# A change to a kernel

A Trainium2 kernel in Tile. Each change is traced through the code before it is run; then its result is given, and at the end why.

## The inputs

From the reference program:

~~~python
D_MODEL = 1024
BATCH = 1
SEQ = 256
DEPTH = 2
HG_HEADS = 4
HG_DK = 128
HG_DV = 128
HG_WIDTH = HG_HEADS * HG_DV
HG_CHUNK = 64
DA_HEADS = 4
DA_HEAD_DIM = 64
DA_V_DIM = 2 * DA_HEAD_DIM
DA_WIDTH = DA_HEADS * DA_V_DIM
Q_BLOCK = 128
D_FF = 2816
N_EXPERTS = 8
TOP_K = 2
D_FF_EXPERT = 3584
N_DENSE = (DEPTH + 1) // 2
N_MOE = DEPTH // 2
ADA_CHUNKS = 6
EPS = 1e-6
IN_SIZES = (HG_HEADS * HG_DK, HG_HEADS * HG_DK, HG_WIDTH, HG_WIDTH,
            DA_HEADS * 2 * DA_HEAD_DIM, DA_HEADS * 2 * DA_HEAD_DIM, DA_WIDTH,
            D_MODEL, D_MODEL)
D_IN = sum(IN_SIZES)
kernel_name = "hybrid_hgrn2_diffattn_moe_adaln"
_drawn_inputs = setup_inputs
def setup_inputs(seed: int = 0) -> dict:
    key = jax.random.key(seed)
    ks = jax.random.split(key, 24)
    f32 = jnp.float32
    D = D_MODEL
    def nrm(k, shape, scale):
        return jax.random.normal(k, shape, f32) * scale
    def gain(k, shape):
        return 1.0 + 0.05 * jax.random.normal(k, shape, f32)
    return {
        "x": nrm(ks[0], (BATCH, SEQ, D), 1.0),
        "c": nrm(ks[1], (BATCH, D), 1.0),
        "ada_w": nrm(ks[2], (DEPTH, D, ADA_CHUNKS * D), 0.5 * D ** -0.5),
        "ada_b": nrm(ks[3], (DEPTH, ADA_CHUNKS * D), 0.02),
        "norm_mix_g": gain(ks[4], (DEPTH, D)),
        "norm_ffn_g": gain(ks[5], (DEPTH, D)),
        "w_in": nrm(ks[6], (DEPTH, D, D_IN), D ** -0.5),
        "hgrn_lb_logits": nrm(ks[7], (DEPTH, HG_HEADS * HG_DK), 0.5),
        "hgrn_norm_g": gain(ks[8], (DEPTH, HG_DV)),
        "da_qnorm_g": gain(ks[9], (DEPTH, DA_HEAD_DIM)),
        "da_knorm_g": gain(ks[10], (DEPTH, DA_HEAD_DIM)),
        "da_lambda": nrm(ks[11], (DEPTH, 4, DA_HEAD_DIM), 0.1),
        "da_subln_g": gain(ks[12], (DEPTH, DA_V_DIM)),
        "w_branch_a": nrm(ks[13], (DEPTH, HG_WIDTH, D), HG_WIDTH ** -0.5),
        "w_branch_b": nrm(ks[14], (DEPTH, DA_WIDTH, D), DA_WIDTH ** -0.5),
        "w_out": nrm(ks[15], (DEPTH, D, D), D ** -0.5),
        "ffn_w1": nrm(ks[16], (N_DENSE, D, D_FF), D ** -0.5),
        "ffn_w3": nrm(ks[17], (N_DENSE, D, D_FF), D ** -0.5),
        "ffn_w2": nrm(ks[18], (N_DENSE, D_FF, D), D_FF ** -0.5),
        "moe_router": nrm(ks[19], (N_MOE, D, N_EXPERTS), D ** -0.5),
        "moe_w1": nrm(ks[20], (N_MOE, N_EXPERTS, D, D_FF_EXPERT), D ** -0.5),
        "moe_w3": nrm(ks[21], (N_MOE, N_EXPERTS, D, D_FF_EXPERT), D ** -0.5),
        "moe_w2": nrm(ks[22], (N_MOE, N_EXPERTS, D_FF_EXPERT, D), D_FF_EXPERT ** -0.5),
    }
def setup_inputs(seed=0):
    import zlib
    import numpy as np
    out = dict(_drawn_inputs(seed))
    spreads = {}
    factors = {'hgrn_norm_g': 4.492,
     'da_qnorm_g': 5.262,
     'da_knorm_g': 4.406,
     'da_lambda': 2.669,
     'da_subln_g': 4.607}
    for name, (base, spread) in spreads.items():
        noise = np.random.default_rng([zlib.crc32(name.encode()), seed]).standard_normal(out[name].shape)
        drawn = base * np.exp(spread * noise) if base else spread * noise
        out[name] = __import__('jax').numpy.asarray(drawn.astype(out[name].dtype))
    for name, factor in factors.items():
        out[name] = (out[name] * factor).astype(out[name].dtype)
    return out
~~~

## The kernel

This version passes the check below. Parts that the changes do not touch are left out, as marked.

~~~python
import math
from contextlib import ExitStack, contextmanager
import concourse.bass as bass
import concourse.tile as tile
from concourse import mybir
from concourse._compat import with_exitstack
F32 = mybir.dt.float32
F32R = mybir.dt.float32r
U8 = mybir.dt.uint8
U32 = mybir.dt.uint32
I32 = mybir.dt.int32
AF = mybir.ActivationFunctionType
ALU = mybir.AluOpType
AX = mybir.AxisListType
P = 128
D = 1024
S = 256
NT = S // P
KD = D // P
DEPTH = 2
HEADS = 4
HD = 64
DFF = 2816
DFE = 3584
NE = 8
EPS = 1e-6
LEVELS = (1, 2, 4, 8, 16, 32, 64)
C_HQ, C_HF, C_HI, C_HG, C_DQ, C_DK, C_DV, C_GA, C_GB = 0, 512, 1024, 1536, 2048, 2560, 3072, 3584, 4608
R_MIX, R_FFN, R_LB, R_QN, R_KN, R_SUB, R_HN, R_ALL = 0, 16, 32, 40, 42, 44, 46, 48
RAW_BUFS, SPLIT_BUFS, MM_BUFS, MS_BUFS = 6, 4, 3, 2
SLOTS = {"mix": {"r": 7, "a": 6, "g": 4}, "ffn": {"r": 12}, "moe": {"r": 8, "a": 6, "g": 4}}
@with_exitstack
def hybrid_trunk(ctx: ExitStack, tc: tile.TileContext, x, c, ada_w, ada_b, norm_mix_g, norm_ffn_g, w_in, lb_logits,
# ... lines 34 to 38 left out
    PSUM = bass.MemoryType.PSUM
    const = ctx.enter_context(tc.tile_pool(name="const", bufs=1))
    keep = ctx.enter_context(tc.tile_pool(name="keep", bufs=2))
    hp = ctx.enter_context(tc.tile_pool(name="hp", bufs=4))
    rawp = ctx.enter_context(tc.tile_pool(name="rawp", bufs=RAW_BUFS))
    splp = ctx.enter_context(tc.tile_pool(name="splp", bufs=SPLIT_BUFS))
    mmp = ctx.enter_context(tc.tile_pool(name="mmp", bufs=MM_BUFS, space=PSUM))
    msp = ctx.enter_context(tc.tile_pool(name="msp", bufs=MS_BUFS, space=PSUM))
    atp = ctx.enter_context(tc.tile_pool(name="atp", bufs=7 - MM_BUFS - MS_BUFS, space=PSUM))
    adp = ctx.enter_context(tc.tile_pool(name="adp", bufs=1, space=PSUM))
    uid = [0]
    def nm(s):
        uid[0] += 1
        return f"{s}_{uid[0]}"
    def w4(name, dt=F32, tag="r"):
        if tag == "h":
            return hp.tile([P, 1024], dt, tag="h", name=nm(name))
        return phase[0].tile([P, 1024], dt, tag=tag, name=nm(name), bufs=SLOTS[phase[1]][tag])
    def mm():
        return mmp.tile([P, 512], F32, tag="mm", name=nm("mm"))
    def ms():
        return msp.tile([P, 512], F32, tag="ms", name=nm("ms"))
    phase = [None, None]
    def at():
        return atp.tile([P, 512], F32, tag="at", name=nm("at"))
    def small(shape, name, dt=F32, bufs=None, pool=None):
        return (pool or phase[0]).tile(shape, dt, tag=name, name=nm(name), **({"bufs": bufs} if bufs else {}))
    @contextmanager
    def new_phase(name):
        with tc.tile_pool(name=nm(name), bufs=2) as pool:
            phase[:] = [pool, name]
            yield
    fillers = []
    filling = [0, 1]
    def load(src, **dims):
        raw = rawp.tile([P, 2048], F32, tag="raw", name=nm("raw"))
        if dims:
            n = src.shape[1] * src.shape[2]
            nc.sync.dma_start(raw[:, :n].rearrange("p (k f) -> p k f", **dims), src)
        else:
            nc.sync.dma_start(raw, src)
        return raw
    def fill():
        filling[0] += 1
        if fillers and filling[0] % filling[1] == 0:
            fillers.pop(0)()
    def split(r):
        dims = list(r.shape[1:])
        n = 1
        for d in dims:
            n *= d
        wh = splp.tile([P, 1024], F32R, tag="wh", name=nm("wh"))[:, :n]
        wl = splp.tile([P, 1024], F32R, tag="wl", name=nm("wl"))[:, :n]
        if len(dims) == 2:
            wh, wl = (q.rearrange("p (a b) -> p a b", a=dims[0]) for q in (wh, wl))
        s_.activation(wh, r, AF.Copy)
        v_.tensor_tensor(wl, r, wh.bitcast(F32), op=ALU.subtract)
        return wh, wl
    def cols_src(w, k0, c0, nk, ncols):
        return w[k0 * P:(k0 + nk) * P, c0:c0 + ncols].rearrange("(k p) f -> p k f", p=P)
    def three(ps, xh, xl, wh, wl, first, last, x_is_moving):
        for i, (a, b) in enumerate(((xh, wh), (xh, wl), (xl, wh))):
            lhs, rhs = (b, a) if x_is_moving else (a, b)
            t_.matmul(ps, lhsT=lhs, rhs=rhs, start=first and i == 0, stop=last and i == 2)
    xT = [const.tile([P, 4, S], F32, name=f"xT{h}") for h in range(2)]
    ident = const.tile([P, P], F32, name="ident")
    cT = const.tile([P, KD], F32, name="cT")
# ... lines 106 to 112 left out
    rows = const.tile([R_ALL, P], F32, name="rows")
# ... lines 114 to 121 left out
    ones = const.tile([P, P], F32, name="ones")
    v_.memset(ones, 1.0)
    mhalf = const.tile([P, 16], F32, name="mhalf")
    v_.memset(mhalf, -0.5)
    cs = const.tile([P, KD], F32, name="cs")
    s_.activation(cs, cT, AF.Silu)
    csr = const.tile([P, KD, 32], F32, name="csr")
    v_.tensor_copy(csr, cs.unsqueeze(2).broadcast_to((P, KD, 32)))
    def ada_steps(l, r):
        got = {}
        wv = ada_w[l].rearrange("(p k) f -> k p f", k=KD)
        def first():
            got["bias"] = adb = small([P, 512], "adb", pool=keep, bufs=1)
            nc.sync.dma_start(adb, ada_b[l, r * 2048:(r + 1) * 2048].rearrange("(q f) -> q f", q=4).unsqueeze(1)
                              .broadcast_to((4, 32, 512)))
            got["ps"] = adp.tile([P, 512], F32, tag="ada", name=nm("ada"))
        def step(k):
# ... lines 139 to 144 left out
            if k == KD - 1:
                row = small([P, 512], "row", pool=keep, bufs=1)
                v_.tensor_tensor(row, got["ps"], got["bias"], op=ALU.add)
                ps = ms()
                for j in range(4):
                    t_.transpose(ps[:, j * P:(j + 1) * P], row[:, j * P:(j + 1) * P], ident)
                col = const.tile([P, 4, 4], F32, name=nm("col"))
                v_.tensor_copy(col, ps.rearrange("p (j q r) -> p q j r", j=4, r=32)[:, :, :, 0])
                got["row"], got["col"] = row, col.rearrange("p q j -> p (q j)")
        return [lambda k=k: step(k) for k in range(KD)], got
    def to_bcast(row, q0, name):
        b = w4(name, tag="a")
        for i in range(2):
            q = q0 + i
            ps = ms()
            t_.matmul(ps, lhsT=ones[32 * q:32 * q + 1, :], rhs=row[32 * q:32 * q + 1, :], start=True, stop=True)
            s_.activation(b[:, i * 512:(i + 1) * 512], ps, AF.Copy)
        return b
    def rstd(dst, sq, n, width):
        v_.tensor_scalar(dst, sq, 1.0 / n, EPS, op0=ALU.mult, op1=ALU.add)
        g_.tensor_tensor(dst, dst, mhalf[:, :width], op=ALU.pow)
    def new_sum():
        return small([P, S], "sumsq", pool=keep)
    def add_square(acc, k):
        sq = small([P, S], "sqk", pool=keep) if k else acc
        s_.activation(sq, xT[k // 4][:, k % 4, :], AF.Square)
        if k:
            v_.tensor_tensor(acc, acc, sq, op=ALU.add)
    def norm_T(acc, gain, sc, sh, want_split):
        gm = small([P, KD], "gm", pool=keep)
        v_.scalar_tensor_tensor(gm, sc, 1.0, gain, op0=ALU.add, op1=ALU.mult)
        ps = ms()
        for t in range(NT):
            t_.matmul(ps[:, t:t + 1], lhsT=acc[:, t * P:(t + 1) * P], rhs=ones[:, 0:1], start=True, stop=True)
        r = small([P, NT], "r", pool=keep)
        rstd(r, ps[:, :NT], D, NT)
        diag = small([P, NT, P], "diag", pool=keep, bufs=1)
        rb = ms()
        for t in range(NT):
            v_.tensor_scalar(diag[:, t, :], ident, r[:, t:t + 1], None, op0=ALU.mult)
            t_.matmul(rb[:, t * P:(t + 1) * P], lhsT=ones, rhs=diag[:, t, :], start=True, stop=True)
        vs, hs, ls = [], [], []
        for h in range(2):
# ... lines 188 to 194 left out
            for i in range(4):
# ... lines 196 to 202 left out
                else:
                    s_.activation(val, val, AF.Identity, bias=sh[:, k:k + 1])
        return (hs, ls) if want_split else vs
    def proj_T(w, c0, xh, xl, nk, evac, ncols):
        cw = 512 if nk == 4 else 256
# ... lines 208 to 226 left out
    def proj_N(w, c0, xh, xl, evac):
        ps = [mm() for _ in range(NT)]
        for k0 in range(0, KD, 4):
            raw = load(cols_src(w, k0, c0, 4, 512), k=4)
            fill()
            for h in range(2):
                wh, wl = split(raw[:, h * 1024:(h + 1) * 1024])
                for t in range(NT):
                    tok = slice(t * P, (t + 1) * P)
                    for k in range(2):
                        kk = k0 + 2 * h + k
                        fs = slice(k * 512, (k + 1) * 512)
                        three(ps[t], xh[kk // 4][:, kk % 4, tok], xl[kk // 4][:, kk % 4, tok], wh[:, fs], wl[:, fs],
                              kk == 0, kk == KD - 1, False)
                    if k0 and h:
                        evac(t, ps[t])
    def residual_T(gate):
        acc = new_sum()
        def evac(g, ps):
            xk = xT[g // 4][:, g % 4, :]
            v_.scalar_tensor_tensor(xk, ps, gate()[:, g:g + 1], xk, op0=ALU.mult, op1=ALU.add)
            add_square(acc, g)
        return acc, evac
    for t in range(NT):
        for j in range(2):
            ps = ms()
            for k in range(4):
                t_.transpose(ps[:, k * P:(k + 1) * P], x_in[t][:, (j * 4 + k) * P:(j * 4 + k + 1) * P], ident)
# ... lines 255 to 262 left out
    pcol = const.tile([P, R_ALL], F32, name="pcol")
    pps = ms()
    t_.transpose(pps[:, :R_ALL], rows, ident[:R_ALL, :R_ALL])
    v_.tensor_copy(pcol, pps[:, :R_ALL])
# ... lines 267 to 272 left out
    lsum = const.tile([P, 2 * DEPTH], F32, name="lsum")
    v_.tensor_reduce(lsum, lprod, axis=AX.X, op=ALU.add)
    lexp = const.tile([P, 2 * DEPTH], F32, name="lexp")
    s_.activation(lexp, lsum, AF.Exp)
    for l in range(DEPTH):
        lam = const.tile([P, 1], F32, name=f"lam{l}")
# ... lines 279 to 282 left out
    lmx = const.tile([P, 4], F32, name="lmx")
    v_.tensor_tensor(lmx, lb0, lb1, op=ALU.max)
    lex = const.tile([P, 2, 4], F32, name="lex")
# ... lines 286 to 288 left out
    lse = const.tile([P, 4], F32, name="lse")
    v_.tensor_tensor(lse, lex[:, 0, :], lex[:, 1, :], op=ALU.add)
    v_.reciprocal(lse, lse)
    lbp = const.tile([P, 2, 4], F32, name="lbp")
    for i in range(2):
        v_.tensor_tensor(lbp[:, i, :], lex[:, i, :], lse, op=ALU.mult)
    gain_q = const.tile([P, DEPTH], F32, name="gain_q")
    v_.tensor_scalar(gain_q, pcol[:, R_QN:R_QN + 2], HD ** -0.5, None, op0=ALU.mult)
    gain_s = const.tile([P, DEPTH], F32, name="gain_s")
# ... lines 298 to 300 left out
    def heads(t):
        return t.rearrange("p (h t) -> p h t", h=HEADS)
    def to_branch(nat, gain, tag, psum):
        hi = heads(w4("oh", F32R, tag))
        lo = heads(w4("ol", F32R, tag))
        for hh in range(2):
# ... lines 307 to 313 left out
            v_.scalar_tensor_tensor(lv_, ps, gain, hv_.bitcast(F32), op0=ALU.mult, op1=ALU.subtract)
        return [hi], [lo]
    def head_rms(src, n, width, name):
        sq = small([P, 512], "sq")
        s_.activation(sq, src, AF.Square)
        ss = small([P, n], name + "s")
        v_.tensor_reduce(ss, sq.rearrange("p (n w) -> p n w", n=n), axis=AX.X, op=ALU.add)
        r = small([P, n], name + "r")
        rstd(r, ss, width, n)
        return r
    def mixer(l, hT):
        xh, xl = hT
        W = w_in[l]
# ... lines 327 to 333 left out
        def ev_f(g, ps):
            s_.activation(f[:, g, :], ps, AF.Sigmoid)
            s_.activation(kq[:, g, :], ps, AF.Sigmoid, scale=-1.0)
            if l > 0:
                v_.tensor_scalar(f[:, g, :], f[:, g, :], lbp[:, 0, g:g + 1], lbp[:, 1, g:g + 1], op0=ALU.mult, op1=ALU.add)
                v_.tensor_scalar(kq[:, g, :], kq[:, g, :], lbp[:, 0, g:g + 1], None, op0=ALU.mult)
# ... lines 340 to 347 left out
            def ev_qk(t, ps, nat=nat):
                r = head_rms(ps, 8, HD, "a")
                v_.tensor_tensor(nat[:, t, :].rearrange("p (n w) -> p n w", n=8), ps.rearrange("p (n w) -> p n w", n=8),
                                 r.unsqueeze(2).broadcast_to((P, 8, HD)), op=ALU.mult)
# ... lines 352 to 354 left out
        def pairs(t, H):
            return t.rearrange("p h t -> p (h t)").rearrange("p (g two w) -> p g two w", two=2, w=H)
        def gram(H, li):
            ps = ms()
            for i in range(NT):
                for h in range(HEADS):
                    at_ = (i * HEADS + h) * HD
                    rhs = q[:, h, i * P:(i + 1) * P].rearrange("p (g two w) -> p g two w", two=2, w=H)[:, :, 1, :]
                    t_.matmul(ps[:, at_:at_ + HD].rearrange("p (g w) -> p g w", w=H), lhsT=kq[:, h, i * P:(i + 1) * P],
                              rhs=rhs, start=True, stop=True)
            dst = sc.rearrange("p i h (g two w) -> p (i h) g two w", two=2, w=H)[:, :, :, 1, :]
            v_.copy_predicated(dst, levels[:, li, :].rearrange("p (g w) -> p g w", w=H).unsqueeze(1).broadcast_to(dst.shape),
                               ps.rearrange("p (n g w) -> p n g w", n=NT * HEADS, w=H))
        for i in range(NT):
            ps = ms()
            tok = slice(i * P, (i + 1) * P)
            for h in range(HEADS):
# ... lines 372 to 378 left out
        for li, H in enumerate(LEVELS):
# ... lines 380 to 385 left out
            if H < LEVELS[-1]:
# ... lines 387 to 389 left out
                used += n
        ps = ms()
        for h in range(HEADS):
            t_.matmul(ps[:, h * P:(h + 1) * P], lhsT=kq[:, h, :P], rhs=q[:, h, P:], start=True, stop=True)
# ... lines 394 to 398 left out
        def ev_hg(t, ps):
            s_.activation(hg[:, t, :], ps, AF.Tanh, scale=0.5)
            v_.scalar_tensor_tensor(hg[:, t, :], hg[:, t, :], 1.0, ps, op0=ALU.add, op1=ALU.mult)
        proj_N(W, C_HG, xh, xl, ev_hg)
        oh = w4("oh").rearrange("p (t f) -> p t f", t=NT)
        for i in range(NT):
            ps = ms()
            for h in range(HEADS):
                hs = slice(h * P, (h + 1) * P)
# ... lines 408 to 415 left out
        v_.tensor_scalar(gain_h, pcol[:, R_HN + l:R_HN + l + 1], 0.5, None, op0=ALU.mult)
        oa = to_branch([oh[:, t, :] for t in range(NT)], gain_h, "r", ms)
        qkT = []
        for nat, gain in zip(qk_n, (gain_q[:, l:l + 1], pcol[:, R_KN + l:R_KN + l + 1])):
            tt = heads(w4("qkT", tag="a"))
            for hh in range(2):
                ps = at()
                for i in range(2):
                    for t in range(NT):
                        t_.transpose(ps[:, i * S + t * P:i * S + (t + 1) * P], nat[:, t, (hh * 2 + i) * P:(hh * 2 + i + 1) * P], ident)
                s_.activation(tt[:, hh * 2:hh * 2 + 2, :].rearrange("p h t -> p (h t)"), ps, AF.Copy, scale=gain)
            qkT.append(tt)
        qT, kT = qkT
        od = w4("od", tag="a").rearrange("p (t f) -> p t f", t=NT)
        for bq in range(NT):
            nk = (bq + 1) * P
            po = ms()
            for hp in range(HEADS // 2):
                pr = small([P, 2, 2, S], "pr")
                for cc in range(2):
                    ps = at().rearrange("p (h s) -> p h s", h=2)[:, :, :nk]
                    rows_ = slice(cc * HD, (cc + 1) * HD)
                    for i in range(2):
                        h = hp * 2 + i
                        t_.matmul(ps[:, i, :], lhsT=qT[rows_, h, bq * P:(bq + 1) * P], rhs=kT[rows_, h, :nk],
                                  start=True, stop=True)
                    v_.tensor_tensor(pr[:, cc, :, :nk], ps, alibi[:, hp * 2:hp * 2 + 2, S - nk:], op=ALU.add)
                mx = small([P, 2, 2], "mx")
                v_.tensor_reduce(mx, pr[:, :, :, :nk], axis=AX.X, op=ALU.max, negate=True)
                sums = small([P, 2, 2], "sums")
                for cc in range(2):
                    for i in range(2):
                        s_.activation(pr[:, cc, i, :nk], pr[:, cc, i, :nk], AF.Exp, bias=mx[:, cc, i:i + 1],
                                      accum_out=sums[:, cc, i:i + 1])
                rc = small([P, 2, 2], "rc")
                v_.reciprocal(rc, sums)
                v_.tensor_scalar(rc[:, 1, :], rc[:, 1, :], lams[l], None, op0=ALU.mult)
                for i in range(2):
                    h = hp * 2 + i
                    w = pr[:, 0, i, :nk]
                    v_.tensor_scalar(pr[:, 1, i, :nk], pr[:, 1, i, :nk], rc[:, 1, i:i + 1], None, op0=ALU.mult)
                    v_.scalar_tensor_tensor(w, w, rc[:, 0, i:i + 1], pr[:, 1, i, :nk], op0=ALU.mult, op1=ALU.subtract)
                    pt = at()
                    for t in range(bq + 1):
                        t_.transpose(pt[:, t * P:(t + 1) * P], pr[:, 0, i, t * P:(t + 1) * P], ident)
                    wT = small([P, S], "wT")
                    s_.activation(wT[:, :nk], pt[:, :nk], AF.Copy)
                    for t in range(bq + 1):
                        t_.matmul(po[:, h * P:(h + 1) * P], lhsT=wT[:, t * P:(t + 1) * P], rhs=dv[:, t, h * P:(h + 1) * P],
                                  start=t == 0, stop=t == bq)
            r = head_rms(po, HEADS, P, "h")
            v_.tensor_tensor(od[:, bq, :].rearrange("p (h f) -> p h f", h=HEADS), po.rearrange("p (h f) -> p h f", h=HEADS),
                             r.unsqueeze(2).broadcast_to((P, HEADS, P)), op=ALU.mult)
        ob = to_branch([od[:, t, :] for t in range(NT)], gain_s[:, l:l + 1], "a", at)
        gates = []
        for c0 in (C_GA, C_GB):
            parts = []
            for i in range(2):
                gt = heads(w4("gt", tag="g"))
                proj_T(W, c0 + i * 512, xh, xl, KD, lambda g, ps, gt=gt: s_.activation(gt[:, g, :], ps, AF.Tanh, scale=0.5), 512)
                parts.append(gt)
            gates.append(parts)
        yh, yl = [], []
        for i in range(2):
            for wb, oo, gt in ((w_branch_a, oa, gates[0]), (w_branch_b, ob, gates[1])):
                def ev_b(g, ps, gt=gt[i]):
                    v_.scalar_tensor_tensor(gt[:, g, :], gt[:, g, :], 1.0, ps, op0=ALU.add, op1=ALU.mult)
                proj_T(wb[l], i * 512, oo[0], oo[1], HEADS, ev_b, 512)
            a, bb = gates[0][i], gates[1][i]
            hi, lo = heads(w4("yh", F32R, "h")), heads(w4("yl", F32R, "h"))
            v_.tensor_tensor(a, a, bb, op=ALU.add)
            s_.activation(hi, a, AF.Copy, scale=0.5)
            v_.scalar_tensor_tensor(lo.rearrange("p h t -> p (h t)"), a.rearrange("p h t -> p (h t)"), 0.5,
                                    hi.rearrange("p h t -> p (h t)").bitcast(F32), op0=ALU.mult, op1=ALU.subtract)
            yh.append(hi)
            yl.append(lo)
        acc, ev_x = residual_T(lambda: ada[l, 1]["col"][:, 0:8])
        proj_T(w_out[l], 0, yh, yl, KD, ev_x, D)
        return acc
    def dense_ffn(hT, l):
        xh, xl = hT
        hh, hl = [], []
        for g0 in range(0, DFF // P, 2):
            if g0 % 4 == 0:
                hh.append(w4("uh", F32R).rearrange("p (g t) -> p g t", g=4))
                hl.append(w4("ul", F32R).rearrange("p (g t) -> p g t", g=4))
            sa = small([P, 2, S], "sa")
            hi, lo = (q[-1][:, g0 % 4:g0 % 4 + 2, :] for q in (hh, hl))
            proj_T(ffn_w1[0], g0 * P, xh, xl, KD, lambda g, ps, sa=sa: s_.activation(sa[:, g, :], ps, AF.Silu), 256)
            def ev_u(g, ps, sa=sa, hi=hi, lo=lo):
                v_.tensor_tensor(sa[:, g, :], sa[:, g, :], ps, op=ALU.mult)
                s_.activation(hi[:, g, :], sa[:, g, :], AF.Copy)
                v_.tensor_tensor(lo[:, g, :], sa[:, g, :], hi[:, g, :].bitcast(F32), op=ALU.subtract)
            proj_T(ffn_w3[0], g0 * P, xh, xl, KD, ev_u, 256)
        acc, ev_x = residual_T(lambda: ada[l, 2]["col"][:, 8:16])
        proj_T(ffn_w2[0], 0, hh, hl, DFF // P, ev_x, D)
        return acc
    def natural_x():
        xs = []
        for t in range(NT):
            xn = w4("xs", tag="a")
            for j in range(2):
                ps = at()
                for k in range(4):
                    t_.transpose(ps[:, k * P:(k + 1) * P], xT[j][:, k, t * P:(t + 1) * P], ident)
                s_.activation(xn[:, j * 512:(j + 1) * 512], ps, AF.Copy)
            xs.append(xn)
        return xs
    def store(xs):
        for t in range(NT):
            nc.sync.dma_start(out[0, t * P:(t + 1) * P, :], xs[t])
    def moe(vs, row2):
        upper = small([P, P], "upper", bufs=1)
        nc.sync.dma_start(upper, k_upper)
        iota = small([P, P], "iota", bufs=1)
        nc.sync.dma_start(iota, k_iota)
        router = small([P, KD, NE], "router", bufs=1)
        nc.sync.dma_start(router, moe_router[0].rearrange("(k p) e -> p k e", p=P))
        upper = small([P, P], "upper", bufs=1)
        nc.sync.dma_start(upper, k_upper)
        iota = small([P, P], "iota", bufs=1)
        nc.sync.dma_start(iota, k_iota)
        router = small([P, KD, NE], "router", bufs=1)
        nc.sync.dma_start(router, moe_router[0].rearrange("(k p) e -> p k e", p=P))
        xs = []
        for t in range(NT):
            xn = w4("xs", tag="a")
            for j in range(2):
                ps = ms()
                for k in range(4):
                    t_.transpose(ps[:, k * P:(k + 1) * P], xT[j][:, k, t * P:(t + 1) * P], ident)
                s_.activation(xn[:, j * 512:(j + 1) * 512], ps, AF.Copy)
            xs.append(xn)
        ps = ms()
        for k in range(KD):
            t_.matmul(ps[:NE, :S], lhsT=router[:, k, :], rhs=vs[k // 4][:, k % 4, :], start=k == 0, stop=k == KD - 1)
        lt = small([NE, S], "lt", bufs=1)
        v_.tensor_copy(lt, ps[:NE, :S])
        lg = ms()[:, :NT * NE].rearrange("p (t e) -> p t e", t=NT)
        for t in range(NT):
            t_.transpose(lg[:, t, :], lt[:, t * P:(t + 1) * P], ident[:NE, :NE])
        mask = small([P, NT, NE], "mask", bufs=1)
        comb = small([P, NT, NE], "comb", bufs=1)
        for t in range(NT):
            m8 = small([P, NE], "m8")
            i8 = small([P, NE], "i8", U32)
            v_.max(m8, lg[:, t, :])
            v_.max_index(i8, m8, lg[:, t, :])
            fi = small([P, NE], "fi")
            v_.tensor_copy(fi, i8)
            oh1, oh2 = small([P, NE], "oh1"), small([P, NE], "oh2")
            v_.tensor_scalar(oh1, iota[:, :NE], fi[:, 0:1], None, op0=ALU.is_equal)
            v_.tensor_scalar(oh2, iota[:, :NE], fi[:, 1:2], None, op0=ALU.is_equal)
            v_.tensor_tensor(mask[:, t, :], oh1, oh2, op=ALU.add)
            w2 = small([P, 2], "w2")
            dl = small([P, 1], "dl")
            v_.tensor_tensor(dl, m8[:, 1:2], m8[:, 0:1], op=ALU.subtract)
            s_.activation(dl, dl, AF.Exp)
            v_.tensor_scalar(w2[:, 0:1], dl, 1.0, None, op0=ALU.add)
            v_.reciprocal(w2[:, 0:1], w2[:, 0:1])
            v_.tensor_tensor(w2[:, 1:2], w2[:, 0:1], dl, op=ALU.mult)
            v_.tensor_scalar(oh2, oh2, w2[:, 1:2], None, op0=ALU.mult)
            v_.scalar_tensor_tensor(comb[:, t, :], oh1, w2[:, 0:1], oh2, op0=ALU.mult, op1=ALU.add)
        ps = ms()
        t_.matmul(ps[:, 0:8], lhsT=upper, rhs=mask[:, 0, :], start=True, stop=True)
        t_.matmul(ps[:, 8:16], lhsT=upper, rhs=mask[:, 1, :], start=True, stop=False)
        t_.matmul(ps[:, 8:16], lhsT=ones, rhs=mask[:, 0, :], start=False, stop=True)
        t_.matmul(ps[:, 16:24], lhsT=ones, rhs=mask[:, 0, :], start=True, stop=False)
        t_.matmul(ps[:, 16:24], lhsT=ones, rhs=mask[:, 1, :], start=False, stop=True)
        posm = small([P, NT, NE], "posm", bufs=1)
        v_.scalar_tensor_tensor(posm.rearrange("p t e -> p (t e)"), ps[:, :16], 1.0, mask.rearrange("p t e -> p (t e)"),
                                op0=ALU.add, op1=ALU.mult)
        v_.tensor_scalar(posm, posm, -1.0, None, op0=ALU.add)
        cnt = small([P, 1], "cnt", bufs=1)
        v_.tensor_reduce(cnt, ps[:, 16:24], axis=AX.X, op=ALU.max)
        cnti = small([P, 1], "cnti", I32, bufs=1)
        v_.tensor_copy(cnti, cnt)
        hnh, hnl = [], []
        for t in range(NT):
            hi, lo = w4("hnh", F32R, "h"), w4("hnl", F32R, "h")
            for j in range(2):
                ps = at()
                for k in range(4):
                    t_.transpose(ps[:, k * P:(k + 1) * P], vs[j][:, k, t * P:(t + 1) * P], ident)
                fs = slice(j * 512, (j + 1) * 512)
                s_.activation(hi[:, fs], ps, AF.Copy)
                v_.tensor_tensor(lo[:, fs], ps, hi[:, fs].bitcast(F32), op=ALU.subtract)
            hnh.append(hi)
            hnl.append(lo)
        g2b = to_bcast(row2, 2, "g2b")
        xs = natural_x()
        def overflow():
            pos2 = small([P, NT, NE], "pos2", bufs=1)
            v_.tensor_scalar(pos2, posm, -128.0, None, op0=ALU.add)
            for e in range(NE):
                pm = small([P, NT, P], "ovp", bufs=1)
                for t in range(NT):
                    v_.tensor_scalar(pm[:, t, :], iota, pos2[:, t, e:e + 1], None, op0=ALU.is_equal)
                xo = w4("xo", tag="g")
                for j in range(2):
                    ps = ms()
                    for k in range(4):
                        for i, (t, part) in enumerate((t, part) for t in range(NT) for part in (hnh, hnl)):
                            ks = slice((j * 4 + k) * P, (j * 4 + k + 1) * P)
                            t_.matmul(ps[:, k * P:(k + 1) * P], lhsT=part[t][:, ks].bitcast(F32), rhs=pm[:, t, :],
                                      start=i == 0, stop=i == 3)
                    s_.activation(xo[:, j * 512:(j + 1) * 512], ps, AF.Copy)
                pt = small([P, NT, P], "ovt", bufs=1)
                ps = ms()
                for t in range(NT):
                    t_.transpose(ps[:, t * P:(t + 1) * P], pm[:, t, :], ident)
                v_.tensor_copy(pt.rearrange("p t s -> p (t s)"), ps[:, :S])
                ps = ms()
                for t in range(NT):
                    t_.matmul(ps[:, 0:1], lhsT=pm[:, t, :], rhs=comb[:, t, e:e + 1], start=t == 0, stop=t == NT - 1)
                ws = small([P, 1], "ovw", bufs=1)
                v_.tensor_copy(ws, ps[:, 0:1])
                hT2 = [w4("ohT", tag="r") for _ in range(4)]
                for ch in range(DFE // 512):
                    pab = [mm() for _ in range(2)]
                    for wm, pa in zip((moe_w1, moe_w3), pab):
                        for k0 in range(0, KD, 2):
                            rw = w4("orw", tag="g")
                            nc.sync.dma_start(rw.rearrange("p (k f) -> p k f", k=2), cols_src(wm[0, e], k0, ch * 512, 2, 512))
                            for k in range(2):
                                t_.matmul(pa, lhsT=xo[:, (k0 + k) * P:(k0 + k + 1) * P], rhs=rw[:, k * 512:(k + 1) * 512],
                                          start=k0 + k == 0, stop=k0 + k == KD - 1)
                    sa = small([P, 512], "sa")
                    s_.activation(sa, pab[0], AF.Silu)
                    v_.tensor_tensor(sa, sa, pab[1], op=ALU.mult)
                    ps = ms()
                    for k in range(4):
                        t_.transpose(ps[:, k * P:(k + 1) * P], sa[:, k * P:(k + 1) * P], ident)
                    s_.activation(hT2[ch // 2][:, (ch % 2) * 512:(ch % 2 + 1) * 512], ps, AF.Copy)
                pd = [mm() for _ in range(2)]
                for k in range(DFE // P):
                    rw = w4("orw", tag="g")
                    nc.sync.dma_start(rw, moe_w2[0, e, k * P:(k + 1) * P, :])
                    for h in range(2):
                        t_.matmul(pd[h], lhsT=hT2[k // 8][:, (k % 8) * P:(k % 8 + 1) * P], rhs=rw[:, h * 512:(h + 1) * 512],
                                  start=k == 0, stop=k == DFE // P - 1)
                for h in range(2):
                    fs = slice(h * 512, (h + 1) * 512)
                    sa = small([P, 512], "sa")
                    v_.scalar_tensor_tensor(sa, pd[h], ws, g2b[:, fs], op0=ALU.mult, op1=ALU.mult)
                    for t in range(NT):
                        ps = ms()
                        t_.matmul(ps, lhsT=pt[:, t, :], rhs=sa, start=True, stop=True)
                        v_.tensor_tensor(xs[t][:, fs], xs[t][:, fs], ps, op=ALU.add)
        plan = []
        for e in range(NE):
            for ch in range(DFE // 512):
                for wm in (moe_w1, moe_w3):
                    for k0 in (0, 4):
                        plan.append((cols_src(wm[0, e], k0, ch * 512, 4, 512), 4))
            for k0 in range(0, DFE // P, 2):
                plan.append((moe_w2[0, e, k0 * P:(k0 + 2) * P, :].rearrange("(k p) f -> p k f", p=P), 2))
        loaded = []
        def ahead(n):
            while len(loaded) < min(n, len(plan)):
                src, k = plan[len(loaded)]
                loaded.append(load(src, k=k))
        ahead(RAW_BUFS)
        used = [0]
        def next_raw():
            ahead(used[0] + 1)
            r = loaded[used[0]]
            used[0] += 1
            return r
        flag = nc.values_load(cnti[0:1, 0:1], min_val=0, max_val=S)
        with tc.If(flag > P):
            overflow()
        for pair in range(NE // 2):
            pm = small([P, NT, 2, P], "pm", F32R)
            for t in range(NT):
                for j in range(2):
                    e = 2 * pair + j
                    v_.tensor_scalar(pm[:, t, j, :], iota, posm[:, t, e:e + 1], None, op0=ALU.is_equal)
            gh, gl = [], []
            for q in range(2):
                hi = w4("gh", F32R, "g").rearrange("p (k s) -> p k s", k=4)
                lo = w4("gl", F32R, "g").rearrange("p (k s) -> p k s", k=4)
                for kk in range(2):
                    for dst, part, cp in ((hi, hnh, s_), (lo, hnl, v_)):
                        ps = ms()
                        for i in range(2):
                            k = q * 4 + kk * 2 + i
                            for t in range(NT):
                                t_.matmul(ps[:, i * S:(i + 1) * S], lhsT=part[t][:, k * P:(k + 1) * P],
                                          rhs=pm[:, t].rearrange("p j s -> p (j s)"), start=t == 0, stop=t == NT - 1)
                        d = dst[:, kk * 2:kk * 2 + 2, :].rearrange("p k s -> p (k s)")
                        if cp is s_:
                            s_.activation(d, ps, AF.Copy)
                        else:
                            v_.tensor_copy(d, ps)
                gh.append(hi)
                gl.append(lo)
            ps = ms()
            for j in range(2):
                for t in range(NT):
                    t_.transpose(ps[:, (j * 2 + t) * P:(j * 2 + t + 1) * P], pm[:, t, j, :].bitcast(F32), ident)
            pt = small([P, 2, NT, P], "pt", F32R)
            s_.activation(pt.rearrange("p j t s -> p (j t s)"), ps, AF.Copy)
            ws = small([P, 2], "ws")
            ps = ms()
            for j in range(2):
                for t in range(NT):
                    t_.matmul(ps[:, j:j + 1], lhsT=pm[:, t, j, :].bitcast(F32), rhs=comb[:, t, 2 * pair + j:2 * pair + j + 1],
                              start=t == 0, stop=t == NT - 1)
            v_.tensor_copy(ws, ps[:, :2])
            for j in range(2):
                slot = slice(j * P, (j + 1) * P)
                uh, ul = [], []
                for ch in range(DFE // 512):
                    pab = []
                    for wm in range(2):
                        pa = mm()
                        for k0 in (0, 4):
                            raw = next_raw()
                            for h in range(2):
                                wh, wl = split(raw[:, h * 1024:(h + 1) * 1024])
                                for k in range(2):
                                    kk = k0 + 2 * h + k
                                    fs = slice(k * 512, (k + 1) * 512)
                                    three(pa, gh[kk // 4][:, kk % 4, slot], gl[kk // 4][:, kk % 4, slot], wh[:, fs], wl[:, fs],
                                          kk == 0, kk == KD - 1, False)
                        pab.append(pa)
                    sa = small([P, 512], "sa")
                    s_.activation(sa, pab[0], AF.Silu)
                    v_.tensor_tensor(sa, sa, pab[1], op=ALU.mult)
                    ps = ms()
                    for k in range(4):
                        t_.transpose(ps[:, k * P:(k + 1) * P], sa[:, k * P:(k + 1) * P], ident)
                    if ch % 2 == 0:
                        uh.append(w4("uh", F32R, "r"))
                        ul.append(w4("ul", F32R, "r"))
                    fs = slice((ch % 2) * 512, (ch % 2 + 1) * 512)
                    s_.activation(uh[ch // 2][:, fs], ps, AF.Copy)
                    v_.tensor_tensor(ul[ch // 2][:, fs], ps, uh[ch // 2][:, fs].bitcast(F32), op=ALU.subtract)
                pd = [mm() for _ in range(2)]
                for k0 in range(0, DFE // P, 2):
                    raw = next_raw()
                    for k in range(2):
                        wh, wl = split(raw[:, k * 1024:(k + 1) * 1024])
                        kk = k0 + k
                        us = slice((kk % 8) * P, (kk % 8 + 1) * P)
                        for h in range(2):
                            fs = slice(h * 512, (h + 1) * 512)
                            three(pd[h], uh[kk // 8][:, us], ul[kk // 8][:, us], wh[:, fs], wl[:, fs],
                                  kk == 0, kk == DFE // P - 1, False)
                ya, yh, yl = w4("ya", tag="a"), w4("yh", F32R, "a"), w4("yl", F32R, "a")
                for h in range(2):
                    fs = slice(h * 512, (h + 1) * 512)
                    v_.scalar_tensor_tensor(ya[:, fs], pd[h], ws[:, j:j + 1], g2b[:, fs], op0=ALU.mult, op1=ALU.mult)
                    s_.activation(yh[:, fs], ya[:, fs], AF.Copy)
                    v_.tensor_tensor(yl[:, fs], ya[:, fs], yh[:, fs].bitcast(F32), op=ALU.subtract)
                    for t in range(NT):
                        ps = ms()
                        t_.matmul(ps, lhsT=pt[:, j, t, :], rhs=yh[:, fs], start=True, stop=False)
                        t_.matmul(ps, lhsT=pt[:, j, t, :], rhs=yl[:, fs], start=False, stop=True)
                        v_.tensor_tensor(xs[t][:, fs], xs[t][:, fs], ps, op=ALU.add)
        store(xs)
    def queue(*rounds):
        for lr in rounds:
            steps, ada[lr] = ada_steps(*lr)
            fillers.extend(steps)
    for l in range(DEPTH):
        if upto <= 2 * l:
            break
        if l == 0:
            queue((0, 1), (0, 2))
            filling[1] = 2
        col = ada[l, 0]["col"]
        with first_phase if l == 0 else new_phase("mix"):
            hT = norm_T(acc, pcol[:, R_MIX + 8 * l:R_MIX + 8 * l + 8], col[:, 8:16], col[:, 0:8], True)
            acc = mixer(l, hT)
        while fillers:
            fillers.pop(0)()
        if upto <= 2 * l + 1:
            break
        if l == 0:
            queue((1, 0), (1, 1), (1, 2))
            filling[1] = 1
        gain = pcol[:, R_FFN + 8 * l:R_FFN + 8 * l + 8]
        sc, sh = ada[l, 2]["col"][:, 0:8], ada[l, 1]["col"][:, 8:16]
        if l % 2 == 0:
            with new_phase("ffn"):
                acc = dense_ffn(norm_T(acc, gain, sc, sh, True), l)
                while fillers:
                    fillers.pop(0)()
        else:
            with new_phase("moe"):
                moe(norm_T(acc, gain, sc, sh, False), ada[l, 2]["row"])
    if upto < 4:
        with new_phase("moe"):
            store(natural_x())
_INS = ["x", "c", "ada_w", "ada_b", "norm_mix_g", "norm_ffn_g", "w_in", "hgrn_lb_logits", "hgrn_norm_g", "da_qnorm_g",
        "da_knorm_g", "da_lambda", "da_subln_g", "w_branch_a", "w_branch_b", "w_out", "ffn_w1", "ffn_w3", "ffn_w2",
        "moe_router", "moe_w1", "moe_w3", "moe_w2"]
_OUTS = [((1, S, D), "float32")]
def _constants():
    import numpy as np
    i = np.arange(P)
    slopes = np.float32(2.0) ** (-8.0 * np.arange(1, HEADS + 1) / HEADS).astype(np.float32)
    dist = (i[:, None] + P - np.arange(S)[None, :]).astype(np.float32)
    alibi = np.where(dist[:, None, :] >= 0, -slopes[None, :, None] * dist[:, None, :], np.float32(-1e30))
    s, t = i[:, None], i[None, :]
    levels = np.stack([((t > s) & ((s ^ t) >= h) & ((s ^ t) < 2 * h)).reshape(P, -1, 2, h)[:, :, 1, :].reshape(P, HD)
                       for h in LEVELS], axis=1)
    return {
        "k_ident": np.eye(P, dtype=np.float32),
        "k_alibi": alibi.astype(np.float32),
        "k_levels": levels.astype(np.float32).reshape(P, -1),
        "k_upper": (s < t).astype(np.float32),
        "k_iota": np.broadcast_to(i.astype(np.float32), (P, P)).copy(),
    }
def kernel(**inputs):
    import numpy as _np
    import concourse.bacc as _bacc
    from concourse.bass_utils import run_bass_kernel_spmd as _run
    nc = _bacc.Bacc("TRN2", target_bir_lowering=False, num_devices=1)
    arrays, args = {}, []
    given = [(n, inputs[n]) for n in _INS] + list(_constants().items())
    for name, a in given:
        a = _np.ascontiguousarray(a)
        arrays[f"in_{name}_dram"] = a
        args.append(nc.dram_tensor(f"in_{name}_dram", a.shape, mybir.dt.from_np(a.dtype), kind="ExternalInput").ap())
    for i, (shape, dtype) in enumerate(_OUTS):
        args.append(nc.dram_tensor(f"out_{i}_dram", shape, mybir.dt.from_np(_np.dtype(dtype)), kind="ExternalOutput").ap())
    with tile.TileContext(nc, schedule_with_timeline_sim=True) as tc:
        hybrid_trunk(tc, *args)
    r = _run(nc, [arrays], core_ids=[0])
    return r.results[0]["out_0_dram"]
~~~

## The check

Each version is built for the chip and then run in the instruction-level simulator with its race detector on. The run must end, and the outputs must be finite and agree with the reference within bounds. A version can fail by a data race, a semaphore race, a deadlock, NaN or inf, wrong values, a read of memory that it has not written, or a refusal by the build. The simulator fills memory that was never written with NaN and refuses most reads of bytes that still belong to an earlier tile. Tile gives a tile its slot at its first write; tiles of one tag take their slots in the order in which the code first writes them, while other ready work may be reordered; a deadlock over slots is found when the kernel is built. The race detector takes semaphore waits and drains, with what follows from them, as order. Queue order serves between TensorE's matmuls and transposes, except in the row-tile case below; on another engine it does not order a compute instruction's write after an earlier compute instruction's read, whatever the distance. It also counts as data races, when nothing orders them, two engines on one PSUM bank and 32-partition quadrant, reads included; two matmuls from different row tiles of one tiling mode into one bank and quadrant; and two Pool instructions in which different Q7 cores both read or both write the same 16 partitions, the cores being counted from each operand's start partition. A wait on an engine's compute instruction covers its earlier compute instructions. Most reads of SBUF or PSUM bytes last written under another tensor's name are refused, padding included.

## Change 1, to the kernel above

~~~diff
--- before.py
+++ after.py
@@ -675,17 +675,13 @@
             while len(loaded) < min(n, len(plan)):
                 src, k = plan[len(loaded)]
                 loaded.append(load(src, k=k))
-        ahead(RAW_BUFS)
         used = [0]
         def next_raw():
             ahead(used[0] + 1)
             r = loaded[used[0]]
             used[0] += 1
             return r
-        flag = nc.values_load(cnti[0:1, 0:1], min_val=0, max_val=S)
-        with tc.If(flag > P):
-            overflow()
-        for pair in range(NE // 2):
+        def gather(pair):
             pm = small([P, NT, 2, P], "pm", F32R)
             for t in range(NT):
                 for j in range(2):
@@ -697,7 +693,7 @@
                 lo = w4("gl", F32R, "g").rearrange("p (k s) -> p k s", k=4)
                 for kk in range(2):
                     for dst, part, cp in ((hi, hnh, s_), (lo, hnl, v_)):
-                        ps = ms()
+                        ps = at()
                         for i in range(2):
                             k = q * 4 + kk * 2 + i
                             for t in range(NT):
@@ -710,19 +706,27 @@
                             v_.tensor_copy(d, ps)
                 gh.append(hi)
                 gl.append(lo)
-            ps = ms()
+            ps = at()
             for j in range(2):
                 for t in range(NT):
                     t_.transpose(ps[:, (j * 2 + t) * P:(j * 2 + t + 1) * P], pm[:, t, j, :].bitcast(F32), ident)
             pt = small([P, 2, NT, P], "pt", F32R)
             s_.activation(pt.rearrange("p j t s -> p (j t s)"), ps, AF.Copy)
             ws = small([P, 2], "ws")
-            ps = ms()
+            ps = at()
             for j in range(2):
                 for t in range(NT):
                     t_.matmul(ps[:, j:j + 1], lhsT=pm[:, t, j, :].bitcast(F32), rhs=comb[:, t, 2 * pair + j:2 * pair + j + 1],
                               start=t == 0, stop=t == NT - 1)
             v_.tensor_copy(ws, ps[:, :2])
+            return gh, gl, pt, ws
+        ahead(RAW_BUFS)
+        gathered = gather(0)
+        flag = nc.values_load(cnti[0:1, 0:1], min_val=0, max_val=S)
+        with tc.If(flag > P):
+            overflow()
+        for pair in range(NE // 2):
+            gh, gl, pt, ws = gathered
             for j in range(2):
                 slot = slice(j * P, (j + 1) * P)
                 uh, ul = [], []
@@ -752,6 +756,8 @@
                     fs = slice((ch % 2) * 512, (ch % 2 + 1) * 512)
                     s_.activation(uh[ch // 2][:, fs], ps, AF.Copy)
                     v_.tensor_tensor(ul[ch // 2][:, fs], ps, uh[ch // 2][:, fs].bitcast(F32), op=ALU.subtract)
+                if j and pair + 1 < NE // 2:
+                    gathered = gather(pair + 1)
                 pd = [mm() for _ in range(2)]
                 for k0 in range(0, DFE // P, 2):
                     raw = next_raw()
~~~

### Trace

1. The hunks in order.
 - Hunk 1 removes `ahead(RAW_BUFS)`, `values_load` and the `tc.If(flag > P)` block from this spot, and turns the head of the pair loop into `def gather(pair)`.
 - Hunk 2 changes the gather products from `ms()` to `at()` (tag "at", PSUM, one bank each).
 - Hunk 3 changes the transposes of `pm` and the `ws` sums to `at()`. It returns `gh, gl, pt, ws`, calls `ahead(RAW_BUFS)`, then `gathered = gather(0)`, and only then comes the If with `overflow()`. The loop unpacks `gathered`. Tags touched are "pm", "g", "pt", "ws", "at".
 - Hunk 4 calls `gather(pair + 1)` when `j` is 1, between the up products and `pd`.

2. PSUM counts. `MM_BUFS` is 3, `MS_BUFS` is 2, so `atp` has 7 - 3 - 2 = 2 slots, and `adp` has 1: 8 banks as before. Each `at()` tile in `gather` is written by TensorE, copied out by `s_` or `v_`, and then dead. Eight such tiles for the products and two more for `pm` and `ws` rotate through two slots. Each has a reader issued before the next but one is written. This closes.

3. Operands. `s_.activation(d, ps, AF.Copy)` and `v_.tensor_copy(d, ps)` read fp32 PSUM and write SBUF; only the bank's owner pool changed. `posm`, `comb`, `hnh`, `hnl` and `iota` are all written before `gather(0)`. Sources are in order.

4. Does the call in hunk 4 overwrite values still needed? `gh, gl, pt, ws` are local names unpacked at the start of the pair, so rebinding `gathered` leaves them alone. For pair 0, `j` = 1, all 7 `ch` trips have issued `three(pa, gh..., gl...)` before `gather(1)`. Its four "g" tiles then wait only for earlier matmuls. "pt" and "ws" have `bufs=2` from the phase pool: pair 0's and pair 1's copies are live together, two slots each. `pm` of pair 0 was last read in `gather(0)`. At pair 3, `pair + 1 < 4` is false, so no call. A middle trip, pair 2, has pair 1's `pt` released after its last `ms()` product. No fault here.

5. Raw stream. `ahead(6)` fills six "raw" slots, and `gather` loads none, so the plan order stays that of `next_raw`. Closed.

6. "g" tag around the If. `SLOTS["moe"]["g"]` is 4. `gather(0)` makes, for q = 0, `hi` and `lo`, and for q = 1, `hi` and `lo`: four first writes, slots 0 to 3, all full. Next in code order is `overflow()`: at e = 0, `xo = w4("xo", tag="g")`, whose first write is `s_.activation(xo[:, ...], ps, AF.Copy)`, the fifth "g" tile. Which slot can it have?

7. A slot frees only when every accessor of its tile is done. The accessors of `gather(0)`'s `gh[0]` include `three(pa, gh[kk // 4]..., ...)` for `kk` 0 to 3, in the pair loop, after the If. `gl[0]` and the `kk` 4 to 7 halves are the same. None of the four has its last reader before `overflow()`.

8. Could those readers be scheduled ahead of the If, as ready work? They write `pa = mm()`, tag "mm". `overflow()` also makes "mm" tiles (`pab`, `pd`), and those come first in code order, so they must be first written first. `pab`'s matmuls read `xo`. So: `xo` waits for a "g" slot; the slot waits for pair 0's matmuls; these write an "mm" tile that follows `pab`; `pab` waits for `xo`. That cycle closes. Moreover the body of the If is one unit that is not interleaved with outside instructions, so pair 0's work cannot slip in between.

9. Does a false flag rescue it? The overflow body is traced and given slots whatever `flag` is at run time, since the If is a runtime branch. Before the change the gather came after the If, so `xo` and `orw` found four empty "g" slots, and the pair loop then reused them. Now they find none.

10. Other tags inside the If. "r" holds `hT2` (4 of 8), "ovp", "ovt", "ovw" and "pos2" are one each and unshared with `gather`, and "sa" is empty then. Only "g" is blocked.

11. Weighing. The hunk 4 prefetch and the move to `at()` close. The hoist of `gather(0)` over the If makes a slot cycle on "g" that no schedule avoids, and it does not depend on the data. The forecast is a deadlock over slots, found at the build.

Verdict before the run: it deadlocks (chance of passing: 3 in 100).

### Result

The version deadlocked.

~~~text
DeadlockException: Deadlock detected!
Tile wh_2219_11199 (needed by I-11201, InstActivation from kernel.py::94) is waiting for a slot of tag 'wh' of pool 'splp' (bufs=4); all of that tag's slots are held by wh_2210_11158, wh_2212_11168, wh_2214_11178, wh_2216_11188.
Tile raw_2254_11348 (needed by I-11349, InstDMACopy from kernel.py::77) is waiting for a slot of tag 'raw' of pool 'rawp' (bufs=6); all of that tag's slots are held by raw_1131_7181, raw_1132_7183, raw_1133_7185, raw_1134_7187, raw_2241_11293, raw_2246_11315.
Tile xo_1154_7280 (needed by I-7274, BassTileConditionalBlock from kernel.py::726) is waiting for a slot of tag 'g' of pool 'moe_1069' (bufs=4); all of that tag's slots are held by gh_1136_7194, gh_1142_7220, gl_1137_7195, gl_1143_7221.
Tile at_2639_12915 (needed by I-12916, InstMatmult from kernel.py::700) is waiting for a slot of tag 'at' of pool 'atp' (bufs=2); all of that tag's slots are held by at_2637_12903, at_2638_12909.
Tile pm_3688_17210 (needed by I-17211, InstTensorScalarPtr from kernel.py::689) is waiting for a slot of tag 'pm' of pool 'moe_1069' (bufs=2); all of that tag's slots are held by pm_2634_12896, pm_3161_15053.
If the tiles on a line above must be live at the same time, raise bufs= for their tag or give some of them another tag.
  line 851, in kernel: with tile.TileContext(nc, schedule_with_timeline_sim=True) as tc:
~~~

## Trying a fix

Steps 6 to 9 found it: xo_1154_7280 is refused while gh_1136_7194, gh_1142_7220, gl_1137_7195 and gl_1143_7221 hold tag 'g'. The overflow tiles need slots that gather(0) does not hold; retagging xo and orw as "r" keeps the hoist.

~~~diff
--- before.py
+++ after.py
@@ -612,5 +612,5 @@
                 for t in range(NT):
                     v_.tensor_scalar(pm[:, t, :], iota, pos2[:, t, e:e + 1], None, op0=ALU.is_equal)
-                xo = w4("xo", tag="g")
+                xo = w4("xo", tag="r")
                 for j in range(2):
                     ps = ms()
@@ -636,5 +636,5 @@
                     for wm, pa in zip((moe_w1, moe_w3), pab):
                         for k0 in range(0, KD, 2):
-                            rw = w4("orw", tag="g")
+                            rw = w4("orw", tag="r")
                             nc.sync.dma_start(rw.rearrange("p (k f) -> p k f", k=2), cols_src(wm[0, e], k0, ch * 512, 2, 512))
                             for k in range(2):
@@ -650,5 +650,5 @@
                 pd = [mm() for _ in range(2)]
                 for k in range(DFE // P):
-                    rw = w4("orw", tag="g")
+                    rw = w4("orw", tag="r")
                     nc.sync.dma_start(rw, moe_w2[0, e, k * P:(k + 1) * P, :])
                     for h in range(2):
~~~

Tag "r" has 8 slots: hT2 takes 4 and xo one, leaving three through which orw rotates, as it did in "g". The pair loop's eight uh and ul tiles come after the If and find these slots released. SBUF totals are unchanged, since shapes and slot counts stay. The risk is a tile of norm_T still holding "r", but its readers finish before hnh and hnl are complete. A pass is likely. Chance of passing: 88 in 100.

The patched version passed the check.

The pass confirms that the "g" cycle blocked the build. The patched version was not run on a chip, and no run shows whether `overflow()` executed. It cures the fault and keeps every hunk of the change. The forecast's "its readers finish before hnh and hnl are complete" is not shown: the router matmuls read `vs` too, and `hnh` does not need them. That `norm_T` may use "r" guesses at left-out lines.

## Why change 1 failed

The deciding rule is that tiles of one tag are first written in code order; it comes from the stated check. It keeps pair 0's `mm()` tiles, whose matmuls would free "g", behind those of `overflow()`. The waits on the other tags are likely work piled up behind this cycle.

On a chip. The build stops while the instructions are being ordered, so no program exists and nothing reaches a chip.

The trace in hindsight. Steps 6 to 8 decided it. The four "g" tiles, the ten `at()` tiles per gather and the seven `ch` trips recount correctly.

The clause of step 8 "so pair 0's work cannot slip in between" is true of the inside of the body, but it does not show that pair 0's work cannot go ahead of the block. The body of the If is one unit, yet outside work may be issued before it: the message lists "wh", "raw" and "pm" tiles of later code already holding slots. The `mm()` order given in the same step is what holds the freeing matmuls back, so the cycle stands.

Step 10, that only "g" blocks the If, is borne out: the patched version only moves tiles of the body off that tag, and it passes.

When a block whose tiles hold slots of a tag is hoisted over a `tc.If`, and those tiles' last readers cannot run before the If, check whether the slots left are enough for the If's body; the body needs its slots even if the flag would be false at run time.
